# A change to a kernel

A Trainium2 kernel in raw Bass. Each change is traced through the code before it is run; then its result is given, and at the end why.

## The inputs

From the reference program:

~~~python
D_MODEL = 1024
BATCH = 1
SEQ = 128
DEPTH = 1
DEC_BATCH = 1
DEC_SEQ = 512
PAST_LEN = 128
GRID_W = 64
RMS_EPS = 1e-6
S5_WIDTH = D_MODEL // 2
S5_GROUP = 16
S5_GROUPS = S5_WIDTH // S5_GROUP
S5_STATE = 64
HG_HEADS = 4
HG_DK = 128
HG_DV = (D_MODEL // 2) // HG_HEADS
HG_WIDTH = HG_HEADS * HG_DV
HG_KW = HG_HEADS * HG_DK
HG_CHUNK = 64
N_EXPERTS = 16
N_GROUPS = 4
EXPERTS_PER_GROUP = N_EXPERTS // N_GROUPS
TOP_K = 2
D_FF = D_MODEL
MOE_BLOCK = 128
IN_COLS = S5_WIDTH + 3 * HG_KW + 2 * HG_WIDTH + 2 * D_MODEL
IN_SPLITS = (S5_WIDTH, S5_WIDTH + HG_KW, S5_WIDTH + 2 * HG_KW, S5_WIDTH + 3 * HG_KW,
             S5_WIDTH + 3 * HG_KW + HG_WIDTH, S5_WIDTH + 3 * HG_KW + 2 * HG_WIDTH,
             S5_WIDTH + 3 * HG_KW + 2 * HG_WIDTH + D_MODEL)
kernel_name = 'hybrid_s5_hgrn2_moe_diffusion_step'
~~~

The reference program's inputs, by name, type and shape:

~~~text
x_prompt: float32 [1, 128, 1024]
x_sample: float32 [1, 512, 1024]
state_s5_re: float32 [1, 1, 2, 32, 64]
state_s5_im: float32 [1, 1, 2, 32, 64]
state_hg: float32 [1, 1, 2, 4, 128, 128]
c: float32 [1, 1024]
c_ctx: float32 [1024]
w_ada: float32 [1, 1024, 6144]
b_ada: float32 [1, 6144]
norm1_w: float32 [1, 1024]
norm2_w: float32 [1, 1024]
w_in: float32 [1, 1024, 5120]
s5_lam_re: float32 [1, 2, 32, 64]
s5_lam_im: float32 [1, 2, 32, 64]
s5_log_step: float32 [1, 2, 32]
s5_b_re: float32 [1, 32, 64, 16]
s5_b_im: float32 [1, 32, 64, 16]
s5_c_re: float32 [1, 32, 16, 64]
s5_c_im: float32 [1, 32, 16, 64]
s5_d: float32 [1, 32, 16]
s5_w_glu: float32 [1, 512, 512]
s5_b_glu: float32 [1, 512]
hg_lb_logits: float32 [1, 2, 512]
hg_norm_w: float32 [1, 512]
w_br_s5: float32 [1, 512, 1024]
w_br_hg: float32 [1, 512, 1024]
w_out: float32 [1, 1024, 1024]
router_w: float32 [1024, 16]
router_b: float32 [16]
moe_w_gate: float32 [1, 16, 1024, 1024]
moe_w_up: float32 [1, 16, 1024, 1024]
moe_w_down: float32 [1, 16, 1024, 1024]
norm_f_w: float32 [1024]
~~~

## The kernel

This version passes the check below. Parts that the changes do not touch are left out, as marked.

~~~python
import itertools
import numpy as np
import concourse.bass as bass
from concourse import mybir
from contextlib import ExitStack
F32 = mybir.dt.float32
I32 = mybir.dt.int32
U8 = mybir.dt.uint8
ALU = mybir.AluOpType
ACT = mybir.ActivationFunctionType
AX = mybir.AxisListType
P = 128
D = 1024
KD = D // P
SAMPLE = 512
PROMPT = 128
TOK = SAMPLE + PROMPT
HALF = TOK // 2
CH = TOK // P
# ... lines 20 to 25 left out
GROUPS, STATE, GC = 32, 64, 16
# ... lines 27 to 32 left out
LEVELS = 7
SMALL_LEVELS = 5
# ... lines 35 to 40 stand in the diff
Y_ROWS = NBLK * MB
DFF = 1024
KF = DFF // P
STAGED = 10
# ... lines 45 to 61 left out
SMALL_COLS = _at
# ... lines 63 to 65 left out
def hybrid_step(nc, x_t, x_rows, pos_rows, small, const, masks, stream, w_out, norm_f, hg_state, router_w,
                w_gate, w_up, w_down, y_rows, s5_new, hg_new):
    ctx = ExitStack()
    with ctx:
        def sem(name):
            return ctx.enter_context(nc.semaphore(name))
        base = nc.sbuf_base
        base = (base + 63) // 64 * 64
        def at(name, offset, shape, dt=F32):
            return nc.alloc_sbuf_tensor_at(name, shape, dt, offset=base + offset)
        top = [0]
# ... lines 77 to 83 left out
        sm = put("small_params", [P, SMALL_COLS])
# ... lines 85 to 105 left out
        ring0 = top[0]
        ring = put("weight_ring", [P, RING, KD, P])
        qs0 = top[0]
# ... lines 109 to 123 left out
        end = top[0]
        top[0] = end + 2048
# ... lines 126 to 157 left out
        gates = at("gates", qs0 + 20480, [P, 2, 2, 2, HALF])
        mtmp = at("merge_tmp", qs0 + 30720, [P, 2, HALF])
        row_src = at("row_source", qs0 + 33280, [P, 64])
        row_out = at("row_out", qs0 + 33536, [64, P])
        a2_row = at("scale2_row", pool0, [P, 2, D])
        b2_row = at("shift2_row", pool0 + 8192, [P, 2, D])
        wo = at("w_out_sb", pool0 + 30720, [P, KD, D])
        xp = at("x_and_pos", pool0 + 63488, [P, 2, 2, D])
        x2 = at("x2", small_end, [P, CH, D])
        g2_row = at("gate2_row", ring0, [P, 2, D])
        nf_row = at("norm_f_row", ring0 + 8192, [P, D])
        g1_row = at("gate1_row", gone, [P, 2, D])
        h2 = at("h2", qs0 + 20480, [P, CH, D])
        h2_t = [at(f"h2_t{c}", ring0 + 12288 + 4096 * (c % 3), [P, KD, P]) for c in range(CH)]
# ... lines 172 to 178 stand in the diff
        ada_rows2 = [ada_rows, ada_rows_b]
        rt = at("router_tiles", gone, [P, 24, CH * EXPERTS])
        rcmp = at("router_compare", gone + 24 * 320, [P, 2, CH * EXPERTS * EPG])
        rint = at("router_ints", gone + 24 * 320 + 2560, [P, 80], I32)
        rw_scaled = at("router_w_scaled", end + 4096, [P, 2, KD, 32])
        rw_shift = at("router_w_shift", end + 6144, [P, KD, 2, EXPERTS])
        rbias = at("router_bias", end + 7168, [P, 2, EXPERTS])
        raw = at("router_raw", end + 7296, [P, CH, EXPERTS])
        part = at("router_parts", end + 7616, [P, 2, P])
        assert end + 7616 + 1024 <= top[0]
# ... lines 189 to 208 stand in the diff
        def pair(job):
            n = job % 3
            return ps[:, 2 * n:2 * n + 2, 0:HALF]
        def pair_flat(job):
            n = job % 3
            return ps[:, 2 * n:2 * n + 2, :]
        def bank(job):
            return ps[:, 6 + job % 2, :]
        u_dram = nc.dram_tensor("u_scratch", [4, P, BLK, NB], F32, kind="Internal").ap()
        g_dram = nc.dram_tensor("g_scratch", [GROUPS, GC, BLK, NB], F32, kind="Internal").ap()
        x_sorted = nc.dram_tensor("x_sorted", [X_ROWS, D], F32, kind="Internal").ap()
        rows_dram = nc.dram_tensor("rows_dram", [64, P], F32, kind="Internal").ap()
        y_sorted = nc.dram_tensor("y_sorted", [Y_ROWS, D], F32, kind="Internal").ap()
# ... lines 222 to 235 left out
        gu_in = [sem(f"gu_in{s}") for s in range(KF)]
        dn_in = [sem(f"dn_in{s}") for s in range(KF)]
        stage_in = [sem(f"stage_in{s}") for s in range(STAGED)]
        stage_full = sem("stage_full")
        slot_free = sem("slot_free")
        slot_filled = sem("slot_filled")
        gate_free = sem("gate_free")
        route_ready = sem("route_ready")
        gu_done = sem("gu_done")
        down_done = sem("down_done")
# ... lines 246 to 264 left out
        rw_in = sem("rw_in")
        rw_ready = sem("rw_ready")
# ... lines 267 to 273 stand in the diff
        got_in = [sem(f"got_in{s}") for s in range(CH)]
# ... lines 275 to 281 stand in the diff
        y_last_ready = sem("y_last_ready")
        summed = sem("summed")
# ... lines 284 to 303 left out
        xt_copied = sem("xt_copied")
        silu_ready = sem("silu_ready")
# ... lines 306 to 322 left out
        logit_in = sem("logit_in")
        sel_ready = sem("sel_ready")
# ... lines 325 to 331 stand in the diff
        for name, count in (("ada1a", 2), ("ss1", 1), ("ada1b", 2), ("u", 4), ("v", 5), ("gt", 8), ("x", 8), ("ff", 4), ("fb_a", 2),
                            ("mid", 34), ("head", 9), ("gate", 12), ("h2t", 10)):
# ... lines 334 to 337 left out
        for name, count in (("ada1", 1), ("k", 4), ("att", 33), ("o", 5),
                            ("rows", 1), ("br", 32), ("wo", 16), ("prefix", 1)):
            V[name] = n
            n += count
        def par(name):
            a, m = SMALL[name]
            return sm[:, a:a + m]
        def con(name):
            a, m = CONST[name]
            return cst[:, a:a + m]
        def bc(ap, axis, m):
# ... lines 349 to 355 stand in the diff
        Y_ZERO = (EXPERTS - 2) * MB
        ZEROED = 16 * ((X_ROWS + P - 1) // P + (Y_ROWS - Y_ZERO + P - 1) // P - 2)
        H2_JOBS = "T0 L0 T1 L1 T2 L2 T3 L3 T4 L4".split()
        def h2_job(kind, c):
            return A["h2t"] + H2_JOBS.index(kind + str(c))
        MID_JOBS = ("Y0 B2 Y1 B3 Y2 Q0 Y3 Q1 Q2 Q3 E0 G0 G1 E1 G2 G3 E2 E3 O0 E4 O1 E5 O2 E6 "
                    "F0 F1 F2 F3 O3 R0 R1 R2 R3 E7").split()
        def mid_job(kind, n):
            return A["mid"] + MID_JOBS.index(f"{kind}{n}")
# ... lines 365 to 388 left out
        def _(sp):
            sp.dma_start(sm[:, :], small).then_inc(small_in, 16)
# ... lines 391 to 410 left out
            sp.dma_start(nf_row[:, :], norm_f[0:1, :].partition_broadcast(P)).then_inc(norm_f_in, 16)
# ... lines 412 to 418 stand in the diff
            first_expert(range(0, 4))
# ... lines 420 to 431 left out
            def next_expert(n, staged):
                b = sp.value_load(rint[0:1, bass.ds(n + START, 1)], min_val=0, max_val=NBLK)
                e = sp.value_load(rint[0:1, bass.ds(n + EXPERT, 1)], min_val=0, max_val=EXPERTS - 1)
                for s in range(staged):
                    sp.wait_ge(slot_filled, n * STAGED + (s + 1 - STAGED))
# ... lines 437 to 462 stand in the diff
            second = sp.value_load(rint[0:1, EXPERT + 1:EXPERT + 2], min_val=0, max_val=EXPERTS - 1)
# ... lines 464 to 472 stand in the diff
            with sp.Fori(2, EXPERTS - 1) as n:
                next_expert(n, STAGED)
# ... lines 475 to 481 left out
        def dest(c, j):
            return rint[:, DEST + CH * j + c:DEST + 1 + CH * j + c]
# ... lines 484 to 490 left out
        def _(pool):
# ... lines 492 to 554 left out
            for c in range(CH):
                for j in range(2):
                    pool.indirect_dma_start(out=x_sorted, out_offset=bass.IndirectOffsetOnAxis(ap=dest(c, j), axis=0),
                                            in_=h2[:, c, :], in_offset=None).then_inc(x_scattered, 16)
            pool.sem_inc(y_copied, 1)
            pool.sem_inc(slot_filled, STAGED)
            pool.wait_ge(route_ready, 1)
            with pool.Fori(1, EXPERTS - 1) as n:
                b = pool.value_load(rint[0:1, bass.ds(n + START, 1)], min_val=0, max_val=NBLK)
                for s in range(STAGED):
                    f = s // 2
                    pool.wait_ge(stage_in[s], n * 16)
                    pool.sem_inc(stage_full, 1)
# ... lines 568 to 574 stand in the diff
            pool.sem_inc(blocks_done, 1)
            pool.wait_ge(blocks_done, 1)
            pool.wait_ge(slot_filled, (EXPERTS - 1) * STAGED)
            for c in range(CH):
                if c >= 2:
                    pool.wait_ge(got_used, c - 1)
                for j in range(2):
                    pool.indirect_dma_start(out=got[2 * (c % 2) + j], out_offset=None, in_=y_sorted,
                                            in_offset=bass.IndirectOffsetOnAxis(ap=dest(c, j), axis=0))\
                        .then_inc(got_in[c], 16)
        @block.scalar
        def _(act):
# ... lines 587 to 609 left out
            nc.scalar.activation(rms[:, :, :], pair(A["ss1"]), ACT.Ln, scale=1.0 / D, bias=eps).then_inc(rms_log, 1)
# ... lines 611 to 623 left out
            def halves(ap):
# ... lines 625 to 639 left out
            for n in range(8):
# ... lines 641 to 648 left out
                nc.scalar.activation(xh[:, SB + 1:NB + 1, c0:c0 + 8].rearrange("p s (a i) -> p a i s", a=2), two,
                                     ACT.Copy).then_inc(act_took, 1)
# ... lines 651 to 792 left out
            take_logit(4)
# ... lines 794 to 850 stand in the diff
                nc.scalar.activation(fsq[:, :], fin[c][:, :], ACT.Square, accum_out=rms2[:, 16 + c:17 + c])\
                    .then_inc(fss_sum, 1)
                act.wait_ge(fss_sum, c + 1)
                nc.scalar.activation(rms2[:, 24 + c:25 + c], rms2[:, 16 + c:17 + c], ACT.Sqrt, scale=1.0 / D, bias=eps)\
                    .then_inc(fss_ready, 1)
        @block.vector
        def _(dve):
            steps = [0]
            vec = nc.vector
            def note(ins):
                steps[0] += 1
                ins.then_inc(dve_step, 1)
# ... lines 863 to 870 left out
            def pos_add():
                xs = x_tt[:, :, 0:SAMPLE].rearrange("p k (r c) -> p k r c", c=64)
                row = bc(par("pos_row").rearrange("p (k r) -> p k r", r=8), 3, 64)
# ... lines 874 to 878 left out
            def norm2(c):
# ... lines 880 to 887 left out
                vec.tensor_tensor(h2[:, c, :], h2[:, c, :], b2_row[:, cv, :], ALU.add).then_inc(h2_ready, 1)
# ... lines 889 to 1052 left out
            vec.nop().then_inc(scan_done, 1)
# ... lines 1054 to 1115 left out
            def take_tiles():
                for a, (c0, c1) in enumerate(TILE_CHUNKS):
# ... lines 1118 to 1120 left out
                    for j in range(4):
                        rows, to = slice(TILE * j, TILE * j + TILE), TILE * (j ^ 1)
# ... lines 1123 to 1125 left out
            def take_halves():
                for a, (c0, c1) in enumerate(HALF_CHUNKS):
# ... lines 1128 to 1130 left out
                    for j in range(2):
                        rows, to = slice(64 * j, 64 * j + 64), 64 * (1 - j)
# ... lines 1133 to 1187 left out
            vec.nop().then_inc(y_s5_ready, 1)
# ... lines 1189 to 1203 left out
            vec.nop().then_inc(dec_ready, 1)
            for j in range(4):
                rows = slice(TILE * j, TILE * j + TILE)
# ... lines 1207 to 1209 left out
            vec.nop().then_inc(att_ready, 1)
# ... lines 1211 to 1217 left out
            vec.nop().then_inc(states_ready, 1)
# ... lines 1219 to 1245 left out
            vec.nop().then_inc(row_out_ready, 1)
# ... lines 1247 to 1285 left out
            vec.nop().then_inc(raw_logit, 1)
# ... lines 1287 to 1339 left out
            cnt, ov, inc, ob, start, after = (rt[:, n, 0:16] for n in (N_CNT, N_OV, N_INC, N_OB, N_START, N_AFTER))
# ... lines 1341 to 1358 left out
            done(vec.tensor_tensor(start, ob, place, ALU.add))
            note(vec.scalar_tensor_tensor(after, start, 1.0, ov, ALU.add, ALU.add))
            done(vec.scalar_tensor_tensor(tile3(N_ROW), bc(start, 1, CH), float(MB), tile3(N_POS), ALU.mult, ALU.add))
# ... lines 1362 to 1367 left out
            for j, n in enumerate((N_A, N_B)):
                done(vec.tensor_tensor(tile3(n), tile3(n), bc(rt[:, N_D5, 5 * j:5 * j + 5], 2, EXPERTS), ALU.is_equal))
# ... lines 1370 to 1375 stand in the diff
            done(vec.tensor_reduce(rt[:, N_T1, 0:NBLK], r1, AX.X, ALU.add))
            note(vec.tensor_copy(rint[:, 0:NBLK], rt[:, N_T1, 0:NBLK]))
            done(vec.tensor_tensor(sq2, bc(ids, 2, EXPERTS), bc(place, 1, EXPERTS), ALU.is_equal))
            done(vec.tensor_tensor(sq1, sq2, bc(start, 1, EXPERTS), ALU.mult))
            note(vec.tensor_reduce(turn, sq1, AX.X, ALU.add))
# ... lines 1381 to 1387 stand in the diff
            done(vec.tensor_scalar(rt[:, N_D5, 10:11], ob[:, 0:1], float(-MB), float(2 * MB), ALU.mult, ALU.add))
            vec.nop().then_inc(route_ready, 1)
            slots = bc(par("count")[:, 0:MB], 1, CH)
            hit1, hit2 = (rcmp[:, j, :].rearrange("p (c t) -> p c t", c=CH) for j in range(2))
            def last_places():
                done(vec.tensor_tensor(rt[:, N_A, 0:10], rt[:, N_D5, 0:10],
                                       rt[:, N_D5, 10:11].broadcast_to((P, 10)), ALU.add))
                note(vec.tensor_scalar(rt[:, N_A, 10:20], rt[:, N_A, 0:10], float(-MB), None, ALU.add))
            def last_hits(u):
                settle()
                note(vec.tensor_tensor(hit1, slots, bc(rt[:, N_A, 10 * u:10 * u + 5], 2, MB), ALU.is_equal))
                done(vec.tensor_tensor(hit2, slots, bc(rt[:, N_A, 10 * u + 5:10 * u + 10], 2, MB), ALU.is_equal))
                note(vec.tensor_tensor(hit1, hit1, bc(rt[:, N_GS, 20:25], 2, MB), ALU.mult))
                note(vec.tensor_tensor(hit2, hit2, bc(rt[:, N_GS, 25:30], 2, MB), ALU.mult))
            def last_pick(u):
                settle()
                note(vec.tensor_tensor(pick[:, u, :, 0, :], hit1, hit2, ALU.add))
                note(vec.tensor_tensor(pick[:, u, :, 1, :], hit1, hit2, ALU.add))
            last2 = dve.value_load(rint[0:1, LAST2:LAST2 + 1], min_val=EXPERTS - 2, max_val=NBLK - 2)
            def add_gathered(n):
# ... lines 1408 to 1410 left out
                row = got[2 * (c % 2) + j]
                if part == 0:
                    dve.wait_ge(got_in[c], 32)
                if part < 2:
                    note(vec.scalar_tensor_tensor(row, row, rt[:, N_GS, 20 + 5 * j + c:21 + 5 * j + c],
# ... lines 1416 to 1418 left out
                note(vec.tensor_tensor(x2[:, c, :], x2[:, c, :], row, ALU.add))
                if part == 3:
                    settle()
                    vec.nop().then_inc(got_used, 1)
            def take_last(u, cv):
                for half in range(2):
                    rows = slice(MB * half, MB * half + MB)
# ... lines 1426 to 1453 stand in the diff
                for _ in range(count):
                    add_gathered(added[0])
                    added[0] += 1
# ... lines 1457 to 1467 stand in the diff
                take_last(u, 1)
                dve.wait_ge(y_last_ready, 2 * u + 2)
                vec.nop().then_inc(y_copied, 1)
            for c in range(CH):
                dve.wait_ge(summed, c + 1)
                vec.tensor_tensor(fin[c][:, :].rearrange("p (a n) -> p a n", a=2), ps[:, 2 * (c % 2):2 * (c % 2) + 2, :],
# ... lines 1474 to 1478 left out
        def _(pe):
            mm = nc.tensor.matmul
# ... lines 1481 to 1520 left out
            def ada(job, t0, count):
                act_bank(job)
                for j in range(count):
                    w = tile(t0 + j)
                    for k in range(KD):
                        rows = slice(32 * (k % 4), 32 * (k % 4) + 32)
# ... lines 1527 to 1623 left out
            for n in range(4):
# ... lines 1625 to 1627 left out
                for jj in range(2):
                    j = 4 * (n // 2) + 2 * jj + g2
                    rows = slice(g2 * STATE, (g2 + 1) * STATE)
# ... lines 1631 to 1647 left out
            def s5_outputs(n):
# ... lines 1649 to 1656 left out
                for i in range(4):
                    pr = 4 * n + i
                    for ri in range(2):
                        for d in range(2):
                            col = d * 32 + ri * PAIRS + pr
                            for lo, hi in ((0, NB),) if d == 0 else ((0, SB), (SB, NB)):
                                for g2 in range(2):
                                    rows = slice(g2 * STATE, (g2 + 1) * STATE)
# ... lines 1665 to 1698 left out
            def select2(i):
# ... lines 1700 to 1702 left out
                nc.tensor.transpose(bank(job)[:, 0:P], ada_rows2[i % 2][:, 0:P], ident).then_inc(for_dve, 1)
            def out_gate(i, a):
                half_project(mid_job("O", i), T_G[i], a)
            def tile_products(name, keys, queries):
                for a, (c0, c1) in enumerate(TILE_CHUNKS):
                    job = att_job(name + str(a))
                    dve_bank(job)
                    for n, (c, h) in enumerate(itertools.product(range(c0, c1), range(HEADS))):
                        for j in range(4):
                            rows, cols = slice(TILE * j, TILE * j + TILE), slice(c * P + TILE * j, c * P + TILE * j + TILE)
# ... lines 1713 to 1723 left out
            def across(name, chunks, size):
                for a, (c0, c1) in enumerate(chunks):
                    job = att_job(name + str(a))
                    dve_bank(job)
                    for n, (c, h) in enumerate(itertools.product(range(c0, c1), range(HEADS))):
                        for j in range(P // size):
                            rows = slice(size * j, size * j + size)
# ... lines 1731 to 1774 left out
            tile_products("D", k_sum, q)
# ... lines 1776 to 1838 left out
            nc.tensor.transpose(bank(job)[0:64, 0:P], row_src[:, :], ident).then_inc(for_dve, 1)
# ... lines 1840 to 1859 left out
            pe.nop().then_inc(tile_used, owed[0])
# ... lines 1861 to 1918 left out
            mm(bank(job)[:, 0:80], con("before"), rt[:, 5, :], start=True, stop=True)
# ... lines 1920 to 2012 stand in the diff
                pe.wait_ge(y_last_ready, 2 * u + cv + 1)
                for half in range(2):
                    rows = slice(MB * half, MB * half + MB)
                    last = mm(ps[:, 2 * (c % 2) + half, :], pick_t[rows, u, c, :], y_last[rows, u, cv, :],
# ... lines 2017 to 2042 left out
        half = 1 << l
        masks[:, l] = (s // (2 * half) == t // (2 * half)) & (s // half != t // half)
    return cst, masks
def _positions():
# ... lines 2047 to 2051 left out
        return np.concatenate([np.sin(ang), np.cos(ang)], axis=-1).astype(np.float32)
    row, col = embed(SAMPLE // grid_w), embed(grid_w)
    full = np.concatenate([np.repeat(row, grid_w, axis=0), np.tile(col, (SAMPLE // grid_w, 1))], axis=-1)
    return row, col, full
def kernel(**inputs):
# ... lines 2057 to 2060 left out
    row, col, full = _positions()
# ... lines 2062 to 2068 left out
        at, n = SMALL[name]
# ... lines 2070 to 2092 left out
    fill("pos_row", row.T.reshape(4, P, 8).transpose(1, 0, 2).reshape(P, 32))
    fill("pos_col", col.T.reshape(4, P, 64).transpose(1, 0, 2).reshape(P, 256))
    fill("id16", np.tile(np.concatenate([np.eye(GC), np.zeros((GC, GC))]), (4, 1)))
    fill("count", np.arange(64)[None, :])
# ... lines 2097 to 2099 left out
    glu = glu.reshape(2, 2, P, 4, P).transpose(0, 2, 1, 3, 4).reshape(2, P, KD, P)
    br = np.concatenate([_tiles(a["w_br_s5"][0], KD), _tiles(a["w_br_hg"][0], KD)], axis=2)
    merge = np.stack([w_in[24:32], br, w_in[32:40]], axis=1).reshape(3 * KD, P, KD, P)
# ... lines 2103 to 2111 stand in the diff
        "pos_rows": full.reshape(SCH, P, D),
        "small": small,
        "const": cst,
        "masks": masks,
        "stream": stream,
        "w_out": a["w_out"][0].reshape(KD, P, D).transpose(1, 0, 2),
# ... lines 2118 to 2126 stand in the diff
    arrays, args = {}, []
    for name, x in ins.items():
        x = np.ascontiguousarray(x)
        arrays["in_" + name] = x
        args.append(nc.dram_tensor("in_" + name, x.shape, mybir.dt.from_np(x.dtype), kind="ExternalInput").ap())
    for name, shape in outs.items():
        args.append(nc.dram_tensor("out_" + name, shape, F32, kind="ExternalOutput").ap())
    hybrid_step(nc, *args)
    r = run_bass_kernel_spmd(nc, [arrays], core_ids=[0])
    y = np.asarray(r.results[0]["out_y_rows"]).reshape(TOK, D)
    s5 = np.asarray(r.results[0]["out_s5_new"]).reshape(2, STATE, 2, 2, PAIRS)
# ... lines 2138 to 2140 left out
~~~

## The check

Each version is built for the chip and then run in the instruction-level simulator with its race detector on. The run must end, and the outputs must be finite and agree with the reference within bounds. A version can fail by a data race, a semaphore race, a deadlock, NaN or inf, wrong values, a read of memory that it has not written, or a refusal by the build. The simulator fills memory that was never written with NaN and refuses most reads of bytes that still belong to an earlier tile.

## Change 1, to the kernel above

~~~diff
--- before.py
+++ after.py
@@ -35,6 +35,9 @@
 TILE = 32
 EXPERTS, EGROUPS, EPG = 16, 4, 4
 MB = 64
+SUB = MB // 2
+Q = 4
+QC = D // Q
 OVER = (2 * TOK - EXPERTS) // MB
 NBLK = EXPERTS + OVER
 X_ROWS = (NBLK + 2) * MB
@@ -172,7 +175,7 @@
         zero = at("zero", end, [P, 512])
         pick = at("last_tokens", ring0 + 17408, [P, 2, CH, 2, MB])
         pick0 = at("first_tokens", ring0 + 22528, [P, CH, MB])
-        pick_t = at("last_tokens_t", qs0, [P, 2, CH, P])
+        pick_t = at("last_tokens_t", end + 4096, [P, 2, CH, P])
         ada_rows = at("ada_rows", end, [P, GRP * P])
         assert base + end + 2048 <= nc.sbuf_usable_end
         ada_rows1 = [at(f"ada_rows1_{i}", pool0 + 2048 * i, [P, GRP * P]) for i in range(4)]
@@ -189,20 +192,22 @@
         rms2 = at("row_rms", gone + 24 * 320 + 2560 + 320, [P, 8 * CH])
         rw = at("router_w_sb", gone + 24 * 320 + 2560 + 512, [P, KD, EXPERTS])
         assert gone + 24 * 320 + 2560 + 512 + 512 <= small_end
-        w_slot = [at(f"expert_w{s}", end - s * 4096, [P, KD, P]) for s in range(3 * KF)]
-        x_blk = at("x_block", qs0, [P, 512])
-        x_blk_t = at("x_block_t", qs0 + 2048, [P, KD, MB])
-        act_t = at("act_t", qs0 + 4096, [P, KF, MB])
-        y_blk = at("y_block", qs0 + 6144, [P, 512])
-        silu = at("silu_tmp", qs0 + 8192, [P, 2, 256])
-        acts = at("activations", qs0 + 10240, [P, 2, 256])
+        w_pair = [at(f"expert_w{k}", end - (3 * k + 1) * 4096, [P, 2, D]) for k in range(KF)]
+        w_down_sb = [at(f"expert_down{j}", end - (3 * j + 2) * 4096, [P, D]) for j in range(KF)]
+        w_slot = [(w_pair[s // 3][:, 1, :], w_pair[s // 3][:, 0, :], w_down_sb[s // 3][:, :])[s % 3] for s in range(3 * KF)]
+        x_blk = at("x_block", qs0, [P, 2, QC])
+        x_blk_t = at("x_block_t", qs0 + 2048, [P, 2, KD, SUB])
+        act_t = at("act_t", qs0 + 4096, [P, KF, 2, SUB])
+        y_blk = at("y_block", qs0 + 6144, [P, 2, QC])
+        silu = at("silu_tmp", qs0 + 8192, [P, 2, QC])
+        acts = at("activations", qs0 + 10240, [P, 2, QC])
         y_last = at("y_last", qs0 + 12288, [P, 2, 2, 512])
         got = [at(f"gathered{i}", qs0 + 20480 + i * 4096, [P, D])[:, :] for i in range(4)]
         b_at = SMALL["b_re"][0]
         y_last_rows = y_last[:, :, :, :].rearrange("p u v n -> p (u v n)")
         stage = [at("staged0", end + 4096, [P, D])[:, :], sm[:, b_at:b_at + D], at("staged2", ring0 + 12288, [P, D])[:, :],
                  y_last_rows[:, 0:D], y_last_rows[:, D:2 * D], at("staged5", qs0 + 36864, [P, D])[:, :]] + got
-        assert end + 8192 <= top[0] and len(stage) == STAGED and qs0 + 40960 <= end - 23 * 4096
+        assert end + 9216 <= top[0] and len(stage) == STAGED and qs0 + 40960 <= end - 23 * 4096
         fin = [at(f"final{i}", pool0 + (10 + i) * 4096, [P, D]) for i in range(CH)]
         fsq = at("final_sq", pool0 + 15 * 4096, [P, D])
         ps = ctx.enter_context(nc.psum_tensor("ps", [P, 8, 512], F32))
@@ -267,7 +272,6 @@
         raw_logit = sem("raw_logit")
         x_blk_in = sem("x_blk_in")
         y_copied = sem("y_copied")
-        xt_done = sem("xt_done")
         y_stored = sem("y_stored")
         y_zeroed = sem("y_zeroed")
         blocks_done = sem("blocks_done")
@@ -275,7 +279,6 @@
         pick_ready = sem("pick_ready")
         pick0_ready = sem("pick0_ready")
         picked0 = sem("picked0")
-        picked0_copied = sem("picked0_copied")
         pick_turned = sem("pick_turned")
         pick_taken = sem("pick_taken")
         got_used = sem("got_used")
@@ -325,7 +328,7 @@
         c_zeroed = sem("c_zeroed")
         xs_ready = sem("xs_ready")
         prod_ready = sem("prod_ready")
-        act_turned = sem("act_turned")
+        half_done = sem("half_done")
         act_ready = sem("act_ready")
         n = 0
         A = {}
@@ -349,7 +352,7 @@
             shape = list(ap.shape)
             return ap.unsqueeze(axis).broadcast_to(tuple(shape[:axis] + [m] + shape[axis:]))
         ident, ones = con("ident"), con("ones")
-        TOTAL, DEST = NBLK, NBLK + 1
+        DEST = NBLK
         START = DEST + 2 * CH
         EXPERT = START + EXPERTS
         LAST2 = EXPERT + EXPERTS
@@ -412,7 +415,7 @@
             def first_expert(slots):
                 for n in slots:
                     f, kind = n // 3, n % 3
-                    sp.dma_start(w_slot[n][:, :, :], (w_gate, w_up, w_down)[kind][0, f, :, :, :])\
+                    sp.dma_start(w_slot[n], (w_gate, w_up, w_down)[kind][0, f, :, :])\
                         .then_inc(dn_in[f] if kind == 2 else gu_in[f], 16)
             sp.wait_ge(zeroed, ZEROED)
             sp.wait_ge(y_zeroed, 32)
@@ -437,26 +440,26 @@
                     load_staged(e, s)
                 load_rest(b, e, staged)
             def load_staged(e, s):
-                sp.dma_start(stage[s], (w_gate, w_up)[s % 2][bass.ds(e, 1), s // 2, :, :, :]
-                             .rearrange("a p k c -> p (a k c)")).then_inc(stage_in[s], 16)
+                sp.dma_start(stage[s], (w_gate, w_up)[s % 2][bass.ds(e, 1), s // 2, :, :]
+                             .rearrange("a p c -> p (a c)")).then_inc(stage_in[s], 16)
             def load_rest(b, e, staged):
                 sp.wait_ge(gu_done, b * KF + (staged // 2 + 1))
                 sp.sem_inc(gate_free, 1)
                 for f in range(staged // 2, KF):
                     if f > staged // 2:
                         sp.wait_ge(gu_done, b * KF + (f + 1))
-                    sp.dma_start(w_slot[3 * f][:, :, :], w_gate[bass.ds(e, 1), f, :, :, :]
-                                 .rearrange("a p k c -> p (a k) c")).then_inc(gu_in[f], 16)
-                    sp.dma_start(w_slot[3 * f + 1][:, :, :], w_up[bass.ds(e, 1), f, :, :, :]
-                                 .rearrange("a p k c -> p (a k) c")).then_inc(gu_in[f], 16)
+                    sp.dma_start(w_slot[3 * f], w_gate[bass.ds(e, 1), f, :, :]
+                                 .rearrange("a p c -> p (a c)")).then_inc(gu_in[f], 16)
+                    sp.dma_start(w_slot[3 * f + 1], w_up[bass.ds(e, 1), f, :, :]
+                                 .rearrange("a p c -> p (a c)")).then_inc(gu_in[f], 16)
                 if staged == 0:
                     for f in range(STAGED // 2):
                         sp.wait_ge(gu_in[f], 64)
                         sp.sem_inc(slot_filled, 2)
                 for f in range(KF):
                     sp.wait_ge(down_done, b * KF + (f + 1))
-                    sp.dma_start(w_slot[3 * f + 2][:, :, :], w_down[bass.ds(e, 1), f, :, :, :]
-                                 .rearrange("a p k c -> p (a k) c")).then_inc(dn_in[f], 16)
+                    sp.dma_start(w_slot[3 * f + 2], w_down[bass.ds(e, 1), f, :, :]
+                                 .rearrange("a p c -> p (a c)")).then_inc(dn_in[f], 16)
             sp.wait_ge(act_took, h2_job("L", CH - 1) + 1)
             sp.wait_ge(route_ready, 1)
             first_b = sp.value_load(rint[0:1, START + 1:START + 2], min_val=0, max_val=NBLK)
@@ -464,9 +467,10 @@
             for s in range(STAGED - 5):
                 load_staged(second, s)
             sp.wait_ge(x_scattered, 16 * 2 * CH)
-            sp.wait_ge(xt_done, 1)
-            for g in range(2):
-                sp.dma_start(x_blk[MB * g:MB * g + MB, :], x_sorted[MB:2 * MB, 512 * g:512 * g + 512]).then_inc(x_blk_in, 16)
+            for h in range(2):
+                sp.dma_start(x_blk[:, h, :], x_sorted[MB + SUB * h:MB + SUB * h + SUB, :].rearrange("t (q c) -> q t c", q=Q))\
+                    .then_inc(x_blk_in, 16)
+            sp.wait_ge(picked0, 1)
             for s in range(STAGED - 5, STAGED):
                 load_staged(second, s)
             load_rest(first_b, second, STAGED)
@@ -568,7 +572,7 @@
                     if s % 2 == 0:
                         pool.wait_ge(gu_done, b * KF + (f + 1))
                         pool.sem_inc(slot_free, 1)
-                    nc.gpsimd.tensor_copy(w_slot[3 * f + s % 2][:, :, :].rearrange("p k c -> p (k c)"), stage[s])\
+                    nc.gpsimd.tensor_copy(w_slot[3 * f + s % 2], stage[s])\
                         .then_inc(slot_filled, 1)
             stored = pool.value_load(rint[0:1, LAST2:LAST2 + 1], min_val=EXPERTS - 2, max_val=NBLK - 2)
             pool.wait_ge(y_stored, stored * 32 + 32)
@@ -794,57 +798,41 @@
             nc.scalar.activation(rms2[:, 33:34], eps, ACT.Sigmoid)
             act.wait_ge(raw_logit, 1)
             nc.scalar.activation(rt[:, 0, :], raw[:, :, :].rearrange("p c e -> p (c e)"), ACT.Sigmoid).then_inc(logit_in, 1)
-            def copy_x():
-                nc.scalar.activation(x_blk_t[:, :, :].rearrange("p (g j) t -> p g j t", g=2),
-                                     ps[:, 6, :].rearrange("p (j g t) -> p g j t", j=4, g=2), ACT.Copy).then_inc(xt_copied, 1)
             act.wait_ge(zeroed, ZEROED)
             act.wait_ge(y_zeroed, 32)
             act.sem_inc(y_stored, 32)
-            act.wait_ge(picked0, 1)
-            nc.scalar.activation(x_blk[:, :], ps[:, 5, :], ACT.Copy).then_inc(picked0_copied, 1)
-            act.wait_ge(xt_done, 1)
-            copy_x()
-            def take_gates(a):
-                nc.scalar.activation(silu[:, a, :], ps[:, 2 * a, 0:256], ACT.Silu).then_inc(silu_ready, 1)
-            def copy_act(a):
-                nc.scalar.activation(act_t[:, 4 * a:4 * a + 4, :].rearrange("p f t -> p (f t)"), ps[:, 5 + 2 * a, 0:256],
-                                     ACT.Copy).then_inc(act_ready, 1)
+            def take_gates(h):
+                nc.scalar.activation(silu[:, h, :], ps[:, h, QC:2 * QC], ACT.Silu).then_inc(silu_ready, 1)
             def load_x(row):
-                for g in range(2):
-                    act.dma_start(x_blk[MB * g:MB * g + MB, :], x_sorted[bass.ds(row, MB), 512 * g:512 * g + 512])\
+                for h in range(2):
+                    act.dma_start(x_blk[:, h, :], x_sorted[bass.ds(row + SUB * h, SUB), :].rearrange("t (q c) -> q t c", q=Q))\
                         .then_inc(x_blk_in, 16)
             act.wait_ge(route_ready, 1)
             last2 = act.value_load(rint[0:1, LAST2:LAST2 + 1], min_val=EXPERTS - 2, max_val=NBLK - 2)
             with act.Fori(0, NBLK) as i:
                 with act.If(i < last2):
-                    for a in range(2):
-                        act.wait_ge(gu_done, i * KF + (4 * a + 4))
-                        take_gates(a)
-                        act.wait_ge(act_turned, i * 2 + (a + 1))
-                        copy_act(a)
-                    act.wait_ge(xt_done, i + 2)
-                    copy_x()
+                    act.wait_ge(half_done, i + 1)
+                    take_gates(0)
+                    act.wait_ge(gu_done, i * KF + KF)
+                    take_gates(1)
+                    act.wait_ge(xt_copied, i + 2)
                     load_x(i * MB + 2 * MB)
                     act.wait_ge(y_copied, i + 2)
-                    for half in range(2):
-                        act.dma_start(y_sorted[bass.ds(i * MB, MB), 512 * half:512 * half + 512],
-                                      y_blk[MB * half:MB * half + MB, :]).then_inc(y_stored, 16)
+                    for h in range(2):
+                        act.dma_start(y_sorted[bass.ds(i * MB + SUB * h, SUB), :].rearrange("t (q c) -> q t c", q=Q),
+                                      y_blk[:, h, :]).then_inc(y_stored, 16)
                 act.nop()
             for u in range(2):
-                for a in range(2):
-                    act.wait_ge(gu_done, last2 * KF + (u * KF + 4 * a + 4))
-                    take_gates(a)
-                    act.wait_ge(act_turned, last2 * 2 + (2 * u + a + 1))
-                    copy_act(a)
-                act.wait_ge(xt_done, last2 + (u + 2))
-                copy_x()
-                load_x(last2 * MB + (u + 2) * MB)
-            act.wait_ge(x_blk_in, last2 * 32 + 96)
-            act.wait_ge(pick_turned, 1)
-            turned = pick_t[:, :, :, :].rearrange("p u c t -> p (u c t)")
-            nc.scalar.activation(turned[:, 0:512], ps[:, 7, :], ACT.Copy)
-            nc.scalar.activation(turned[:, 512:1024], ps[:, 5, :], ACT.Copy)
-            nc.scalar.activation(turned[:, 1024:1280], ps[:, 6, 0:256], ACT.Copy).then_inc(pick_taken, 1)
+                act.wait_ge(half_done, last2 + (u + 1))
+                take_gates(0)
+                act.wait_ge(gu_done, last2 * KF + (u * KF + KF))
+                take_gates(1)
+                if u == 0:
+                    act.wait_ge(pick_turned, 1)
+                    turned = pick_t[:, :, :, :].rearrange("p u c t -> p (u c t)")
+                    nc.scalar.activation(turned[:, 0:512], ps[:, 7, :], ACT.Copy)
+                    nc.scalar.activation(turned[:, 512:1024], ps[:, 5, :], ACT.Copy)
+                    nc.scalar.activation(turned[:, 1024:1280], ps[:, 6, 0:256], ACT.Copy).then_inc(pick_taken, 1)
             nc.scalar.activation(rms2[:, 32:33], eps, ACT.Sqrt)
             for c in range(CH):
                 act.wait_ge(x3_ready, c + 1)
@@ -1370,6 +1358,8 @@
                 done(vec.tensor_tensor(rt[:, n, :], rt[:, n, :], rt[:, N_W, :], ALU.mult))
                 done(vec.tensor_reduce(rt[:, N_GS, 20 + 5 * j:25 + 5 * j], tile3(n), AX.X, ALU.add))
             vec.tensor_copy(rint[:, DEST:DEST + 2 * CH], rt[:, N_D5, 0:10]).then_inc(dest_ready, 1)
+            dve.wait_ge(picked0, 1)
+            vec.transpose(x_blk_t[:, :, :, :].rearrange("p h k t -> p (h k t)"), ps[:, 5, :]).then_inc(xt_copied, 1)
             own = bc(par("count")[:, 0:NBLK], 2, EXPERTS)
             r1 = rcmp[:, :, :].rearrange("p a n -> p (a n)")[:, 0:NBLK * EXPERTS].rearrange("p (j e) -> p j e", j=NBLK)
             done(vec.tensor_tensor(r1, own, bc(after, 1, NBLK), ALU.is_ge))
@@ -1381,7 +1371,6 @@
             done(vec.tensor_tensor(sq2, sq2, bc(ids, 1, EXPERTS), ALU.mult))
             done(vec.tensor_reduce(key, sq2, AX.X, ALU.add))
             done(vec.tensor_reduce(ob[:, 0:1], after, AX.X, ALU.max))
-            note(vec.tensor_copy(rint[:, TOTAL:TOTAL + 1], ob[:, 0:1]))
             note(vec.tensor_copy(rint[:, EXPERT:EXPERT + EXPERTS], key))
             done(vec.tensor_scalar(rint[:, START:START + EXPERTS], turn, -1.0, None, ALU.add))
             note(vec.tensor_scalar(rint[:, LAST2:LAST2 + 1], ob[:, 0:1], -2.0, None, ALU.add))
@@ -1426,28 +1415,41 @@
                     last = vec.tensor_tensor(y_last[rows, u, cv, :], ps[rows, 4, :],
                                              g2_row[rows, cv, 512 * half:512 * half + 512], ALU.mult)
                 last.then_inc(y_last_ready, 1)
-            def take_prod(a):
-                vec.tensor_tensor(acts[:, a, :], silu[:, a, :], ps[:, 2 * a + 1, 0:256], ALU.mult).then_inc(prod_ready, 1)
-            for a in range(2):
-                dve.wait_ge(silu_ready, a + 1)
-                take_prod(a)
-                if a == 0:
+            def take_prod(h):
+                vec.tensor_tensor(acts[:, h, :], silu[:, h, :], ps[:, h, 0:QC], ALU.mult).then_inc(prod_ready, 1)
+            def turn_act(h):
+                vec.transpose(act_t[:, :, h, :], acts[:, h, :].rearrange("p (j l) -> p j l", l=SUB)).then_inc(act_ready, 1)
+            def turn_x():
+                vec.transpose(x_blk_t[:, :, :, :].rearrange("p h k t -> p (h k t)"),
+                              x_blk[:, :, :].rearrange("p h c -> p (h c)")).then_inc(xt_copied, 1)
+            for h in range(2):
+                dve.wait_ge(silu_ready, h + 1)
+                take_prod(h)
+                dve.wait_ge(prod_ready, h + 1)
+                turn_act(h)
+                if h == 0:
                     last_places()
-                last_hits(a)
-                last_pick(a)
+                last_hits(h)
+                last_pick(h)
             settle()
             vec.nop().then_inc(pick_ready, 1)
+            dve.wait_ge(x_blk_in, 32)
+            turn_x()
             dve.wait_ge(down_done, KF)
             dve.wait_ge(y_stored, 32)
-            vec.tensor_copy(y_blk[:, :], ps[:, 4, :]).then_inc(y_copied, 1)
+            vec.tensor_copy(y_blk[:, :, :].rearrange("p h c -> p (h c)"), ps[:, 4, :]).then_inc(y_copied, 1)
             with dve.Fori(1, NBLK) as i:
                 with dve.If(i < last2):
-                    for a in range(2):
-                        dve.wait_ge(silu_ready, i * 2 + (a + 1))
-                        take_prod(a)
+                    for h in range(2):
+                        dve.wait_ge(silu_ready, i * 2 + (h + 1))
+                        take_prod(h)
+                        dve.wait_ge(prod_ready, i * 2 + (h + 1))
+                        turn_act(h)
+                    dve.wait_ge(x_blk_in, i * 32 + 32)
+                    turn_x()
                     dve.wait_ge(down_done, i * KF + KF)
                     dve.wait_ge(y_stored, i * 32 + 32)
-                    vec.tensor_copy(y_blk[:, :], ps[:, 4, :]).then_inc(y_copied, 1)
+                    vec.tensor_copy(y_blk[:, :, :].rearrange("p h c -> p (h c)"), ps[:, 4, :]).then_inc(y_copied, 1)
                 dve.nop()
             added = [0]
             def add_some(count):
@@ -1457,11 +1459,16 @@
             dve.wait_ge(gate2_in, 16)
             for u, (ahead, beside, behind) in enumerate(((0, 0, 6), (3, 6, 5))):
                 add_some(ahead)
-                dve.wait_ge(silu_ready, last2 * 2 + (2 * u + 1))
-                take_prod(0)
-                add_some(beside)
-                dve.wait_ge(silu_ready, last2 * 2 + (2 * u + 2))
-                take_prod(1)
+                for h in range(2):
+                    dve.wait_ge(silu_ready, last2 * 2 + (2 * u + h + 1))
+                    take_prod(h)
+                    dve.wait_ge(prod_ready, last2 * 2 + (2 * u + h + 1))
+                    turn_act(h)
+                    if h == 0:
+                        add_some(beside)
+                if u == 0:
+                    dve.wait_ge(x_blk_in, last2 * 32 + 32)
+                    turn_x()
                 add_some(behind)
                 dve.wait_ge(down_done, last2 * KF + (u * KF + KF))
                 take_last(u, 0)
@@ -1920,93 +1927,90 @@
             mm(bank(job)[:, 80:160], ones, rt[:, 5, :], start=True, stop=True).then_inc(for_dve, 1)
             pe.wait_ge(h2_ready, CH)
             pe.wait_ge(pick0_ready, 1)
-            def turn_x():
-                for j in range(4):
-                    last = nc.tensor.transpose(ps[:, 6, j * P:(j + 1) * P], x_blk[:, j * P:(j + 1) * P], ident)
-                last.then_inc(xt_done, 1)
-            def gates(s):
-                half, kp = s // 4, s % 4
-                for k2 in range(2):
-                    for w in range(2):
-                        rows = w_slot[3 * s + w][:, :, :].rearrange("p k c -> p (k c)")
-                        for g in range(2):
-                            at_col = 512 * k2 + 256 * g
-                            last = mm(ps[MB * g:MB * g + MB, 2 * half + w, 0:256], x_blk_t[:, 2 * kp + k2, :],
-                                      rows[:, at_col:at_col + 256], start=(kp == 0 and k2 == 0), stop=(kp == 3 and k2 == 1))
-                last.then_inc(gu_done, 1)
-            def turn_act(a):
-                for j in range(2):
-                    last = nc.tensor.transpose(ps[:, 5 + 2 * a, j * P:(j + 1) * P], acts[:, a, j * P:(j + 1) * P], ident)
-                last.then_inc(act_turned, 1)
-            def down(f):
+            def gates(h, k):
+                for g in range(Q):
+                    last = mm(ps[SUB * g:SUB * g + SUB, h, :].rearrange("p (w c) -> p w c", w=2), x_blk_t[:, h, k, :],
+                              w_pair[k][:, :, QC * g:QC * g + QC], start=(k == 0), stop=(k == KD - 1))
+                if h == 1:
+                    last.then_inc(gu_done, 1)
+                elif k == KD - 1:
+                    last.then_inc(half_done, 1)
+            def down(h, j):
+                for g in range(Q):
+                    last = mm(ps[SUB * g:SUB * g + SUB, 4, QC * h:QC * h + QC], act_t[:, j, h, :],
+                              w_down_sb[j][:, QC * g:QC * g + QC],
+                              start=(j == 0), stop=(j == KF - 1))
+                if h == 1:
+                    last.then_inc(down_done, 1)
+            def down_both(j):
                 for half in range(2):
-                    last = mm(ps[MB * half:MB * half + MB, 4, :], act_t[:, 4 * (f // 4) + 2 * (f % 2) + f // 2 % 2, :],
-                              w_slot[3 * f + 2][:, 4 * half:4 * half + 4, :].rearrange("p k c -> p (k c)"),
-                              start=(f == 0), stop=(f == KF - 1))
+                    last = mm(ps[MB * half:MB * half + MB, 4, :], act_t[:, j, :, :].rearrange("p h t -> p (h t)"),
+                              w_down_sb[j][:, 512 * half:512 * half + 512],
+                              start=(j == 0), stop=(j == KF - 1))
                 last.then_inc(down_done, 1)
             pe.wait_ge(act_took, h2_job("L", CH - 1) + 1)
-            for c in range(CH):
-                for g in range(2):
-                    last = mm(ps[MB * g:MB * g + MB, 5, :], pick0[:, c, :], h2[:, c, 512 * g:512 * g + 512],
-                              start=(c == 0), stop=(c == CH - 1))
+            for h in range(2):
+                for c in range(CH):
+                    for q4 in range(Q):
+                        last = mm(ps[SUB * q4:SUB * q4 + SUB, 5, QC * h:QC * h + QC], pick0[:, c, SUB * h:SUB * h + SUB],
+                                  h2[:, c, QC * q4:QC * q4 + QC], start=(c == 0), stop=(c == CH - 1))
             last.then_inc(picked0, 1)
-            pe.wait_ge(picked0_copied, 1)
-            turn_x()
             pe.wait_ge(xt_copied, 1)
-            for s in range(KF):
-                pe.wait_ge(gu_in[s], 32)
-                gates(s)
-                if s == 4:
-                    pe.wait_ge(prod_ready, 1)
-                    turn_act(0)
-            for f in range(KF):
-                if f == 2:
-                    pe.wait_ge(prod_ready, 2)
-                    turn_act(1)
-                if f % 4 == 0:
-                    pe.wait_ge(act_ready, f // 4 + 1)
-                pe.wait_ge(dn_in[f], 16)
-                down(f)
-                if f == KF - 2:
-                    pe.wait_ge(x_blk_in, 32)
-                    turn_x()
+            for k in range(KD):
+                pe.wait_ge(gu_in[k], 32)
+                gates(0, k)
+            for k in range(KD):
+                gates(1, k)
+            for h in range(2):
+                pe.wait_ge(act_ready, h + 1)
+                for j in range(KF):
+                    if h == 0:
+                        pe.wait_ge(dn_in[j], 16)
+                    down(h, j)
             pe.wait_ge(route_ready, 1)
-            blocks = pe.value_load(rint[0:1, TOTAL:TOTAL + 1], min_val=EXPERTS, max_val=NBLK)
+            last2 = pe.value_load(rint[0:1, LAST2:LAST2 + 1], min_val=EXPERTS - 2, max_val=NBLK - 2)
+            def wait_gates(e, k):
+                if k < STAGED // 2:
+                    pe.wait_ge(slot_filled, e * STAGED + (2 * k + 2))
+                else:
+                    pe.wait_ge(gu_in[k], e * 32 + 32)
             with pe.Fori(1, NBLK) as i:
-                with pe.If(i < blocks):
+                with pe.If(i < last2):
                     e = pe.value_load(rint[0:1, bass.ds(i, 1)], min_val=0, max_val=EXPERTS - 1)
                     pe.wait_ge(xt_copied, i + 1)
-                    for s in range(KF):
-                        if s < STAGED // 2:
-                            pe.wait_ge(slot_filled, e * STAGED + (2 * s + 2))
-                        else:
-                            pe.wait_ge(gu_in[s], e * 32 + 32)
-                        gates(s)
-                        if s == 4:
-                            pe.wait_ge(prod_ready, i * 2 + 1)
-                            turn_act(0)
-                    for f in range(KF):
-                        if f == 2:
-                            pe.wait_ge(prod_ready, i * 2 + 2)
-                            turn_act(1)
-                        if f % 4 == 0:
-                            pe.wait_ge(act_ready, i * 2 + (f // 4 + 1))
-                        pe.wait_ge(dn_in[f], e * 16 + 16)
-                        if f == 0:
-                            pe.wait_ge(y_copied, i + 1)
-                        if f == KF // 2:
-                            pe.wait_ge(x_blk_in, i * 32 + 32)
-                        down(f)
-                        if f == KF // 2:
-                            turn_x()
+                    for k in range(KD):
+                        wait_gates(e, k)
+                        gates(0, k)
+                    for k in range(KD):
+                        gates(1, k)
+                    pe.wait_ge(act_ready, i * 2 + 1)
+                    pe.wait_ge(y_copied, i + 1)
+                    for j in range(KF):
+                        pe.wait_ge(dn_in[j], e * 16 + 16)
+                        down(0, j)
+                    pe.wait_ge(act_ready, i * 2 + 2)
+                    for j in range(KF):
+                        down(1, j)
                 pe.nop()
-            pe.wait_ge(pick_ready, 1)
-            pe.wait_ge(xt_copied, blocks + 1)
-            pe.nop()
-            for n in range(2 * CH):
-                last = nc.tensor.transpose(ps[:, (7, 5, 6)[n // 4], (n % 4) * P:(n % 4 + 1) * P],
-                                           pick[:, n // CH, n % CH, :, :].rearrange("p a t -> p (a t)"), ident)
-            last.then_inc(pick_turned, 1)
+            for u in range(2):
+                e = pe.value_load(rint[0:1, bass.ds(last2 + u, 1)], min_val=0, max_val=EXPERTS - 1)
+                pe.wait_ge(xt_copied, last2 + (u + 1))
+                for k in range(KD):
+                    wait_gates(e, k)
+                    gates(0, k)
+                for k in range(KD):
+                    gates(1, k)
+                if u == 0:
+                    pe.wait_ge(pick_ready, 1)
+                    for n in range(2 * CH):
+                        last = nc.tensor.transpose(ps[:, (7, 5, 6)[n // 4], (n % 4) * P:(n % 4 + 1) * P],
+                                                   pick[:, n // CH, n % CH, :, :].rearrange("p a t -> p (a t)"), ident)
+                    last.then_inc(pick_turned, 1)
+                pe.wait_ge(act_ready, last2 * 2 + (2 * u + 2))
+                pe.wait_ge(y_copied, last2 + (u + 1))
+                for j in range(KF):
+                    pe.wait_ge(dn_in[j], e * 16 + 16)
+                    down_both(j)
             pe.wait_ge(pick_taken, 1)
             def add_last(c, u):
                 cv = 0 if c < SCH else 1
@@ -2103,9 +2107,8 @@
     mid = [ada[16:20], glu[0:1], ada[20:24], glu[1:2], ada[24:32], w_in[20:21], ada[32:36], w_in[21:22], ada[36:40],
            w_in[22:23], ada[40:44], w_in[23:24], ada[44:48]]
     stream = np.concatenate([ada[0:16], w_in[0:4], w_in[16:20], w_in[8:16], w_in[4:8]] + mid + [merge], axis=0)
-    def expert_cols(w):
-        halves = w.reshape(EXPERTS, 4, 2, P, 2, 512).transpose(0, 4, 1, 3, 2, 5)
-        return np.ascontiguousarray(halves).reshape(EXPERTS, KF, P, KD, P)
+    def expert_rows(w):
+        return np.ascontiguousarray(w.reshape(EXPERTS, Q, KD, SUB, D).transpose(0, 2, 1, 3, 4)).reshape(EXPERTS, KF, P, D)
     ins = {
         "x_t": x_all.T.reshape(KD, P, TOK).transpose(1, 0, 2),
         "x_rows": x_all.reshape(CH, P, D),
@@ -2118,9 +2121,9 @@
         "norm_f": a["norm_f_w"].reshape(1, D),
         "hg_state": a["state_hg"][0, 0],
         "router_w": a["router_w"].reshape(KD, P, EXPERTS).transpose(1, 0, 2),
-        "w_gate": expert_cols(a["moe_w_gate"][0]),
-        "w_up": expert_cols(a["moe_w_up"][0]),
-        "w_down": a["moe_w_down"][0].reshape(EXPERTS, KF, P, KD, P),
+        "w_gate": expert_rows(a["moe_w_gate"][0]),
+        "w_up": expert_rows(a["moe_w_up"][0]),
+        "w_down": expert_rows(a["moe_w_down"][0]),
     }
     outs = {"y_rows": (CH, P, D), "s5_new": (P, SLOT), "hg_new": (2, HEADS, P, P)}
     nc = bacc.Bacc("TRN2", target_bir_lowering=False, num_devices=1)
~~~

### Trace

1. Hunks in order.
 - Constants: SUB=32, Q=4, QC=256.
 - `pick_t`: moved from `qs0` to `end + 4096`, 5120 bytes.
 - Layouts: `w_pair[k]` holds up and gate, `w_down_sb[j]` holds down. `x_blk`, `x_blk_t`, `act_t` and `y_blk` are reshaped at their old offsets. The assert grows to `end + 9216`.
 - Semaphores: `xt_done`, `picked0_copied` and `act_turned` go, `half_done` comes.
 - `rint`: TOTAL is dropped, DEST=35.
 - SP: 2-D weight loads, quartered x load, new `picked0` wait before stages 5 to 9.
 - Pool: only the copy destination is rewritten.
 - ACT: PSUM copies of x and act are gone; it reads banks 0 and 1.
 - DVE: gains transposes for x and activations, and increments `xt_copied` and `act_ready`.
 - PE: gates go to banks 0 and 1, down to bank 4; the last two blocks stand outside the loop.
 - Host: `expert_rows` for all three weights.

2. Is the new layout arithmetic right? x_blk row 32q+t, column h*256+32k+i, holds token 32h+t, feature 256q+32k+i. The vector transpose works on independent 32×32 blocks, as the Trainium skill states under the three transpose paths. So `x_blk_t[32q+i, h, k, t]` receives that value. The host `reshape(EXPERTS, Q, KD, SUB, D).transpose(0, 2, 1, 3, 4)` puts feature 256q+32k+i at tile k, row 32q+i. The contraction rows agree.

3. Gates: the output is `ps[32g:32g+32, h, :]`, split as two runs of 256, 512 columns in all. The rhs `w_pair[k][:, :, QC*g:...]` has w=0 for up and w=1 for gate, because `w_slot` maps s%3==0 to `[:, 1, :]`. ACT takes Silu of columns 256:512, gate; DVE multiplies by 0:256, up. Correct.

4. Down: `turn_act(h)` turns acts row 32g+t, column 32j+l, into `act_t[32g+l, j, h, t]`, hidden feature 256g+32j+l, matching the down rows. Output row 32g+t, column 256h+c, is token 32h+t, feature 256g+c. The store unfolds exactly that. `down_both` uses 64 tokens (h t) and rows 64*half, which is what `take_last` reads.

5. Do the start flags of the h=1 pass destroy the h=0 result in bank 4? A start clears written-bits of the bank in its quadrant, not data. The h=0 group has ended by then, so its columns stay. The same reasoning covers bank 5 in the first pick, where h=0 ends before h=1 begins. Gate groups in one bank lie in separate quadrants.

6. Block 0. PE fills bank 5 and raises `picked0`; DVE waits on it, transposes from PSUM and sets `xt_copied` to 1. Could DVE block itself? PE needs `pick0_ready` and `h2_ready`. The increment of `pick0_ready` is not printed; the lines from the new wait down to `route_ready` are all printed and contain none, so it stands earlier. The other PE wait is ACT's L4 job, which comes before `take_logit(4)` returns. No cycle shows.

7. x traffic. SP loads block 1: `x_blk_in`=32. DVE block 0 waits 32, turns, `xt_copied`=2. ACT i=0 waits 2, loads block 2, total 64. DVE i=1 waits 1*32+32=64. For last2=14, ACT's last trip i=13 loads block 15 and brings 480; DVE in u=0 waits 14*32+32=480. Its turn gives `xt_copied`=16, and PE u=1 waits last2+2=16. Exact.

8. Can `turn_x` overwrite `x_blk_t` while gates read it? It follows `silu_ready` for h=1, which follows `gu_done` of all eight k, raised only in h=1 after every h=0 matmul. TensorE matmuls complete in program order per the skill's TensorE page. That closes it.

9. Are banks 0 and 1 rewritten too early? PE's next block waits `xt_copied` from a DVE transpose after both products, whose completions were awaited via `prod_ready`. During a block PE writes bank 1 while ACT reads bank 0, then bank 4 while ACT and DVE read bank 1. ACT and DVE are never on one bank together, since each product waits for its Silu. Different banks do not collide.

10. Read-after-write on DVE: `turn_act` reads `acts` after `dve.wait_ge(prod_ready, h + 1)`; loop form 2i+h+1; tail 2*last2+2u+h+1. All equal the counts. `act_ready` is two per block: PE waits 2i+1, 2i+2, then 2*last2+2u+2.

11. y path. Pool adds 1 to `y_copied`; block 0's copy makes 2. PE i=1 waits 2, ACT i=0 waits 2. Tail u=0 waits last2+1; u=1 waits last2+2, given by the DVE nop after `take_last(0, 1)`. `y_stored` keeps 32 per block, so `y_blk` is free before each copy.

12. Weights. A slot is refilled after `gu_done` b*8+f+1, now the h=1 use of k=f, which is the last use. `down_done` likewise counts only the last h. PE e=14 waits 150 at k=4; Pool supplies 10+14*10=150. For position 15, SP's direct branch adds 10. Lines invoking that last expert are left out.

13. `pick_t` overlaps `staged0`. Is a staged weight lost? The ACT write follows `pick_turned`, which follows gates of block last2, whose position is at least 14, hence `slot_filled` >= 150: every Pool copy is done. The owner of bytes `end+8640` to `end+9216`, and `top[0]`, are in left-out lines, so that part cannot be closed.

14. Stages 5 to 9 lie over `h2`. Scatters are covered by `x_scattered`, the pick matmuls by the added `sp.wait_ge(picked0, 1)`. x_blk itself is no longer a staging place for block 0, so dropping `xt_done` there leaves no reader.

15. Indices: `rint` uses 35+10+16+16+1=78 of 80. `last2 + 1` is at most 34. x_sorted top row is 34*64+128+64=2368, equal to X_ROWS. `w_pair[0]` spans `end-4096` to `end+4096`, the former slots 1 and 0. TOTAL's only printed reader is gone.

16. Legality. Matmuls have K=128, M=32 at output partitions 0, 32, 64, 96, at most 512 columns. DVE may read PSUM; the fp32 transpose writes SBUF. Whether the builder takes a [4,32,256] DRAM view against a [128,256] tile in `dma_start`, and a strided 3-D transpose output, is something the Trainium skill does not say. Element order matches on both sides of the DMA.

17. Weighing: no race, count error or layout error is found. The residual risks are builder acceptance of those two forms and the hidden space at `end+9216`. The riskiest new access is the `pick_t` write over `staged0`, closed by PE's `slot_filled` wait in `wait_gates` before `pick_turned`. The forecast is a pass.

Verdict before the run: it passes the check (chance of passing: 77 in 100).

### Result

The version passed the check. It also gave the right result on a Trainium2 chip.

## Why change 1 passed

A near version read memory that it had not written, or went out of bounds:

~~~text
RuntimeError: Attempt to read data for sbuf tensor expert_w0_150 (id: 107) accessed memory that's potentially conflicting with
  - last_tokens_t_134 (line 78, 
~~~

From that version to this one:

~~~diff
--- before.py
+++ after.py
@@ -176,5 +176,5 @@
         pick = at("last_tokens", ring0 + 17408, [P, 2, CH, 2, MB])
         pick0 = at("first_tokens", ring0 + 22528, [P, CH, MB])
-        pick_t = at("last_tokens_t", end, [P, 2, CH, P])
+        pick_t = at("last_tokens_t", end + 4096, [P, 2, CH, P])
         ada_rows = at("ada_rows", end, [P, GRP * P])
         assert base + end + 2048 <= nc.sbuf_usable_end
@@ -206,5 +206,5 @@
         b_at = SMALL["b_re"][0]
         y_last_rows = y_last[:, :, :, :].rearrange("p u v n -> p (u v n)")
-        stage = [at("staged0", end + 5120, [P, D])[:, :], sm[:, b_at:b_at + D], at("staged2", ring0 + 12288, [P, D])[:, :],
+        stage = [at("staged0", end + 4096, [P, D])[:, :], sm[:, b_at:b_at + D], at("staged2", ring0 + 12288, [P, D])[:, :],
                  y_last_rows[:, 0:D], y_last_rows[:, D:2 * D], at("staged5", qs0 + 36864, [P, D])[:, :]] + got
         assert end + 9216 <= top[0] and len(stage) == STAGED and qs0 + 40960 <= end - 23 * 4096
~~~

The easiest place to break was the home of `pick_t`. ACT now writes it inside `if u == 0`, with one block of gate matmuls still to come. `w_pair[0]` is [P, 2, D] at `end - 4096`, so it holds 8192 bytes per partition, up to `end + 4096`; its upper half, `w_pair[0][:, 1, :]`, is the gate weights of k=0. `pick_t` is 2\*5\*128\*4 = 5120 bytes.

At `end`, as in the near version, it covers that half. The `expert_w0` read in the message is likely `gates(h, 0)` for u=1: the message names both tensors, not the instruction pair. At `end + 4096` the tile starts exactly where `w_pair[0]` stops.

The new place overlaps `staged0`, `end + 4096` to `end + 8192`. The ACT copies wait for `pick_turned`, which PE raises after the gates of block `last2`. That block's position is at least 14, so `wait_gates` has seen 14\*10 + 10 = 150 in `slot_filled`: Pool's last staged copy is done. Before the change `pick_t` lay at `qs0` and was written only after `pe.wait_ge(xt_copied, blocks + 1)`.

The deciding rule comes from the code's offsets and the message: bytes still to be read as weights must not be overwritten by another tensor.

The trace in hindsight. The forecast was right. Step 13 decided the `staged0` overlap. The near version's danger was only half met: step 15 gave the range of `w_pair[0]`, but no step set it against the start of `pick_t` or the gates of u=1.

Step 15, "x_sorted top row is 34\*64+128+64=2368", is false: `i < last2` with `last2` at most 33 gives i=32 and 32\*64+128+64=2240. Step 16, "Matmuls have K=128, M=32", is false for `down_both`, where M is 64.

Step 6 guessed at left-out lines for `pick0_ready` and the L4 job; step 12 left the last expert's call open. The pass settles the builder's acceptance of the DMA view and strided transpose, and the space to `end + 9216`.

To carry over. When a scratch tile moves and its write moves ahead of the last block, set its byte range against every weight tile still to be read, and name the wait that retires each tile it does overlap.
